# A change to a kernel

A Trainium2 kernel in raw Bass. Each change is traced through the code before it is run; then its result is given, and at the end why.

## The inputs

From the reference program:

~~~python
D_MODEL = 1024
BATCH = 1
SEQ = 512
DEPTH = 2
GRID_W = 64
CTX_LEN = 256
D_FF = 4 * D_MODEL
N_MOD = 6
MLA_HEADS = 8
QK_NOPE = 64
QK_ROPE = 32
QK_DIM = QK_NOPE + QK_ROPE
V_DIM = 64
MLA_WIDTH = MLA_HEADS * V_DIM
Q_LORA = 256
KV_LORA = 128
AXIS_DIM = QK_ROPE // 2
ROPE_THETA = 10000.0
Q_BLOCK = 128
SM_SCALE = 1.0 / math.sqrt(QK_DIM)
CONF_WIDTH = 256
CONF_K = 31
SC_WIDTH = 256
SC_K = 3
MIX_WIDTH = MLA_WIDTH + CONF_WIDTH + SC_WIDTH
Q_END = Q_LORA
KV_START = Q_END
KV_END = KV_START + KV_LORA
ROPE_END = KV_END + QK_ROPE
CONF_END = ROPE_END + 2 * CONF_WIDTH
IN_WIDTH = CONF_END + 3 * SC_WIDTH
EPS = 1e-6
DN_HEADS = 4
DN_DK = 128
DN_DV = 128
DN_CONV = 4
DN_CHUNK = 64
DN_WIDTH = DN_HEADS * DN_DV
POOL_WINDOWS = (2, 4, 8, 16)
POOL_GROUP = 128
POOL_WIDTH = POOL_GROUP * len(POOL_WINDOWS)
SA_HEADS = 4
SA_HEAD_DIM = 128
SA_WIDTH = SA_HEADS * SA_HEAD_DIM
IDX_HEADS = 4
IDX_DIM = 64
TOPK_MAX = 256
NORM_EPS = 1e-6
N_BRANCH = 3
BRANCH_WIDTH = 512
def setup_inputs(seed=0):
    out = dict(first_inputs(seed))
    for name, value in second_inputs(seed + 1).items():
        if name != "x":
            out[name + "_2"] = value
    return out
def setup_inputs(seed=0):
    import zlib
    import numpy as np
    out = dict(_drawn_inputs(seed))
    spreads = {}
    factors = {'g_q': 7.514,
     'conf_dw_b': 5.848,
     'conf_ln_g': 3.876,
     'conf_ln_b': 8.0,
     'norm_g_2': 3.262,
     'gate_b_2': 8.0,
     'dn_onorm_2': 8.0,
     'q_norm_2': 8.0,
     'k_norm_2': 8.0}
    for name, (base, spread) in spreads.items():
        noise = np.random.default_rng([zlib.crc32(name.encode()), seed]).standard_normal(out[name].shape)
        drawn = base * np.exp(spread * noise) if base else spread * noise
        out[name] = jnp.asarray(drawn.astype(out[name].dtype))
    for name, factor in factors.items():
        out[name] = (out[name] * factor).astype(out[name].dtype)
    return out
~~~

## The kernel

This version passes the check below. Parts that the changes do not touch are left out, as marked.

~~~python
import math
from contextlib import ExitStack
import numpy as np
import concourse.bass as bass
from concourse import mybir
L = 2
NH, QD = 8, 96
BIG = 1.0e30
SMALL = -3.0e38
MARK = -3.3e38
SM1 = 1.0 / math.sqrt(96.0)
SM2 = 128.0 ** -0.5
# ... lines 13 to 88 left out
def constants():
# ... lines 90 to 116 left out
    both = np.concatenate([ar, ac], 1)
# ... lines 118 to 127 left out
    def matmul(self, o, l, r, **k):
        COUNT[0] += 2 if l.dtype == mybir.dt.float32 else 1
        return self.e.matmul(o, l, r, **k)
# ... lines 131 to 137 left out
class Engine:
    def __init__(self, eng, sem, chain, task):
        self.eng, self.sem, self.chain, self.seen, self.task = eng, sem, chain, {}, task
    def wait(self, *toks):
        for t in toks:
            if t is None:
                continue
            if isinstance(t, list):
                self.wait(*t)
                continue
            sem, value = t
            if self.seen.get(sem.name, 0) < value:
                self.seen[sem.name] = value
                self.eng.wait_ge(sem.h, value)
    def __call__(self, make, *waits):
        self.wait(*waits)
        if self.chain:
            self.wait(self.last())
# ... lines 156 to 159 left out
    def quiet(self, make, *waits):
        self.wait(*waits)
        make(self.eng)
    def dma(self, make, sem, *waits):
        self.wait(*waits)
# ... lines 165 to 167 left out
    def last(self):
        return (self.sem, self.sem.n) if self.sem.n else None
# ... lines 170 to 202 left out
def program(nc, a_wbig, a_wmod, a_x, a_ctx, a_cv, a_cols1, a_cols2, a_rows2, a_const, a_out, stop=None):
    f32, f32r = mybir.dt.float32, mybir.dt.float32r
    ALU, ACT, AX = mybir.AluOpType, mybir.ActivationFunctionType, mybir.AxisListType
# ... lines 206 to 211 left out
    with ctx:
# ... lines 213 to 218 left out
        def sb(shape, dt=f32, stack=None):
# ... lines 220 to 222 left out
            for e_ in (V, A, G, S):
                e_.wait(*toks)
# ... lines 225 to 227 left out
        V, A, G, P, S = (Engine(e, sem(n), n in ("s_v", "s_a", "s_g"), task) for e, n in ((nc.vector, "s_v"), (nc.scalar, "s_a"), (nc.gpsimd, "s_g"),
                                                        (nc.tensor, "s_p"), (nc.sync, "s_s")))
        P.eng = Px(P.eng)
        X = sb([128, 4, 1024])
# ... lines 232 to 263 left out
        def pair():
            sm = task[0].small
            n = next(n for n in sm if n % 2 == 0 and n + 1 in sm and not busy[n] and not busy[n + 1])
            sm.remove(n)
            sm.remove(n + 1)
            sm += [n, n + 1]
# ... lines 270 to 275 left out
        def bank():
            sm = task[0].small
            n = next(n for n in sm if not busy[n])
            sm.remove(n)
            sm.append(n)
            busy[n] = True
            return BK[n], n, list(bfree[n])
        def free_bank(n, *toks):
            busy[n] = False
            bfree[n] = list(toks)
# ... lines 286 to 293 stand in the diff
                due += ratio
                while left and due >= 1.0:
                    due -= 1.0
                    task[0] = side
                    left = next(other, "end") != "end"
                task[0] = main
            task[0] = side
            side.small, side.spare = list(range(4, 8)), None
            if left:
                run(other)
            task[0] = main
            main.small = [4, 5, 6, 7]
            for k_, v_ in side.lasts.items():
                main.lasts[k_] = max(main.lasts.get(k_, v_), v_, key=lambda t: t[1])
# ... lines 308 to 313 left out
        def load_rest():
            for dst, src in ((XC[:, :, :], a_ctx), (cols2[:, :, :], a_cols2), (rows2[:, :, :], a_rows2),
                             (X[:, :, :], a_x)):
# ... lines 317 to 337 left out
        def release_raw(u, *toks):
            raw_free[u % NR] = list(toks)
            released.add(u)
# ... lines 341 to 345 left out
        def split(u):
# ... lines 347 to 353 left out
            t2 = G(lambda e: e.tensor_tensor(lo, raw, hi.bitcast(f32), ALU.subtract), parts[u], t1, w_free[s])
# ... lines 355 to 362 left out
        fill = {"work": iter(()), "rate": 0.0, "due": 0.0}
        def tick():
            fill["due"] += fill["rate"]
            while fill["due"] >= 1.0:
                fill["due"] -= 1.0
                next(fill["work"], None)
        def start_fill(work, rate):
            fill.update(work=work, rate=rate, due=0.0)
            next(work)
        def gap(n):
            if task[0] is main:
                for _ in range(n):
                    next(fill["work"], None)
        def end_fill():
            run(fill["work"])
            fill["rate"] = 0.0
        later = []
        def defer(f):
            later.append(f)
# ... lines 382 to 384 left out
        def gemm(key, mode, act, T, tiles, w, evac, ready):
# ... lines 386 to 389 left out
            for kh in range(tiles // 2):
# ... lines 391 to 397 left out
                for k in range(2):
                    kk = 2 * kh + k
                    P.wait(t1, t2, ready[kk] if isinstance(ready, dict) else ready)
                    for b in range(nb):
                        if kk == 0:
                            P.wait(gfree[task[0].gb[b]])
                        for n, (wp, ap) in enumerate(((hi3, aH), (hi3, aL), (lo3, aH))):
                            if mode == "TM":
                                lhs, rhs = ap[:, kk, 128 * b:128 * b + 128], wp[:, k, :]
                                out = GB[b][:, 0:w]
                            else:
                                lhs, rhs = wp[:, k, 128 * b:128 * b + 128], ap[:, kk, 0:T]
                                out = GB[b][:, 0:T]
                            first, final = kk == 0 and n == 0, kk == tiles - 1 and n == 2
                            def mm(e, out=out, lhs=lhs, rhs=rhs, first=first, final=final):
                                return e.matmul(out, lhs, rhs, start=first, stop=final)
# ... lines 414 to 427 left out
        def rstd(out, ss, n, inv, eps, *waits):
            t = V(lambda e: e.tensor_scalar(out, ss, inv, eps, ALU.mult, ALU.add), *waits)
            return G(lambda e: e.tensor_tensor(out, out, half[:, 0:n], ALU.pow), t)
        def sumsq(src, junk, out, *waits):
            return A(lambda e: e.activation(junk, src, ACT.Square, accum_out=out), *waits)
        t0 = G(lambda e: e.memset(half[:, :], -0.5))
        for e_ in (V, A, G, P):
            e_.wait(loaded)
        P.wait(t0)
# ... lines 437 to 440 left out
        def fence():
            toks = list(task[0].lasts.values())
            for e_ in (V, A, G, P):
                e_.wait(*toks)
        s_mod = [sem(f"s_mod{n}") for n in range(16)]
        modtok = {}
        def modulation(i, slots, lo, hi):
            sc = scope()
            ring = [sb([128, 8, 128], stack=sc) for _ in range(slots)]
            rows = [sb([2, 128], stack=sc) for _ in range(2)]
            free, used = [None] * slots, [None, None]
            got = {}
            bm = c1("b_mod", i)
            def load(j):
                if j < hi:
                    n = j % slots
                    src = a_wmod[(48 * i + j) * 131072:(48 * i + j + 1) * 131072].rearrange("(p n) -> p n", p=128)
                    dst = ring[n][:, :, :].rearrange("p k n -> p (k n)")
                    got[j] = S.dma(lambda e: e.dma_start(dst, src), s_mod[n], free[n])
            def turn(j, a):
                rw = rows[j % 2]
                B, bn, w0 = bank()
                P.wait(a, w0)
                used[j % 2] = P(lambda e: e.transpose(B[:, 0:2], rw[:, :], ident[0:2, 0:2]))
                t = A(lambda e: e.activation(MODS[i][:, j, :], B[:, 0:2], ACT.Identity, bias=bm[:, j:j + 1]),
                      used[j % 2])
                free_bank(bn, t)
                derived(i, j, t)
            for j in range(lo, lo + slots):
                load(j)
            yield
            for j in range(lo, hi):
                W, rw = ring[j % slots], rows[j % 2]
                B, bn, w0 = bank()
                P.wait(got[j], scv_ready, w0)
                for k in range(8):
                    def mm(e, k=k):
                        return e.matmul(B[0:2, 0:128], SCV[:, k, :], W[:, k, :], start=(k == 0), stop=(k == 7))
                    tok = P(mm) if k == 7 else P.quiet(mm)
                a = A(lambda e: e.activation(rw[:, :], B[0:2, 0:128], ACT.Copy), tok, used[j % 2])
                free_bank(bn, a)
                free[j % slots] = tok
                if j > lo:
                    turn(j - 1, last)
                    load(j - 1 + slots)
                last = a
                yield
            turn(hi - 1, last)
            sc.close()
# ... lines 490 to 500 left out
        def first_modulation():
# ... lines 502 to 505 left out
            got, free = {}, [None] * 16
# ... lines 507 to 514 left out
            for g in range(6):
                B, bn, w0 = bank()
                P.wait(scv_ready, w0)
                for j in range(4 * g, 4 * g + 4):
                    P.wait(got[j])
# ... lines 520 to 529 left out
                P.wait(a, w0)
# ... lines 531 to 540 left out
        def store_split(src, k, dst, tmp_free, *waits):
            h, l = dst
            t1 = V(lambda e: e.tensor_copy(h, src), *waits)
            t2 = G(lambda e: e.tensor_tensor(l, src, h.bitcast(f32), ALU.subtract), t1, *waits)
            return [t1, t2]
        def prep(x, nt, scale, shift, stk, afree):
            T = 128 * nt
            A.wait(afree)
# ... lines 549 to 557 left out
            tm = [sb([128, T], stack=stk) for _ in range(2)]
            xfree, tfree = [None, None], [[], []]
            ready = {}
            for k in range(8):
# ... lines 562 to 566 left out
                P.wait(a, w0)
# ... lines 568 to 577 left out
                else:
                    e1 = A(lambda e: e.activation(f[:, :], B[:, 0:T], ACT.Identity, bias=shift(k),
                                                  scale=scale(k)), tok, tfree[k % 2])
# ... lines 581 to 585 left out
        def row_of(col, stk, *waits):
            row = sb([128, 1024], stack=stk)
            Q, qn, w0 = pair()
            P.wait(w0, *waits)
            P.wait(modtok[0], modtok.get(1))
            for j in range(8):
                tok = P(lambda e: e.matmul(Q[:, 128 * j:128 * j + 128],
                                           col[:, j:j + 1].to_broadcast([128, 128]), ident, start=True, stop=True))
# ... lines 594 to 596 left out
        def residual(x, y, nt, row, trow, stk, ready):
# ... lines 598 to 603 left out
            tr = rstd(r, task[0].st[:, 0:nt], nt, 1.0 / 1024, 1e-6, tk)
            for t in range(nt):
                a = V(lambda e: e.scalar_tensor_tensor(y[:, t, :], y[:, t, :], r[:, t:t + 1], row[:, :],
                                                       ALU.mult, ALU.mult), tr, trow)
                V(lambda e: e.tensor_tensor(x[:, t, :], x[:, t, :], y[:, t, :], ALU.add), a)
        def rotate(dst, p1, p2, co, si, tmp, waits):
            d1, d2 = dst
            ta, tb, tc, td = tmp
            a = V(lambda e: e.tensor_tensor(ta, p1, co, ALU.mult), *waits)
            b = V(lambda e: e.tensor_tensor(tb, p2, si, ALU.mult))
            c = G(lambda e: e.tensor_tensor(tc, p2, co, ALU.mult), *waits)
            d = G(lambda e: e.tensor_tensor(td, p1, si, ALU.mult))
            u = V(lambda e: e.tensor_tensor(d1, ta, tb, ALU.subtract), a, b, c, d)
            return [u, V(lambda e: e.tensor_tensor(d2, tc, td, ALU.add), c, d)]
        def transposes(out, srcs, waits):
            P.wait(*waits)
            for j, (o, s_) in enumerate(zip(out, srcs)):
                f = (lambda e, o=o, s_=s_: e.transpose(o, s_, ident))
                if j < len(srcs) - 1:
                    P.quiet(f)
                else:
                    return P(f)
        def attention1(qtm, ktm, Vb, nk, nt, Z8, stk, finish, aside):
# ... lines 627 to 630 left out
            sm = task[0].st
# ... lines 632 to 636 left out
            def load_head(h, last):
# ... lines 638 to 642 left out
                got, at = [eq], eq
                for k0 in range(0, nk, 4):
# ... lines 645 to 651 left out
                    got.append(at)
                if h < 2:
                    for k0 in range(0, nk, 4):
# ... lines 655 to 659 left out
                        got.append(at)
                free_pair(qn, [at, eq])
                kq[h] = got
            def logits(u):
                h, t = divmod(u, nt)
                b, n, m = h % 2, u % 3, u % 2
                Q, qn, w0 = pair()
                P.wait(w0, kq[h])
                for j in range(2):
                    c0, cn = j * nh, min(nh, nk * 128 - j * nh)
                    tok = P(lambda e: e.matmul(Q[:, 512 * j:512 * j + cn], QT[b][:, 128 * t:128 * t + 128],
                                               KT[b][:, c0:c0 + cn], start=True, stop=True))
                free_h[b] = [tok]
# ... lines 673 to 679 stand in the diff
            def turned(u, job):
                Q, qn, te, rs, ri = job
                n, m = u % 3, u % 2
                tn = V(lambda e: e.reciprocal(ri, rs), te)
                tok = transposes([Q[:, 128 * j:128 * j + 128] for j in range(nk)],
                                 [PP[m][:, 128 * j:128 * j + 128] for j in range(nk)], [te])
                free_p[m] = tok
# ... lines 687 to 691 left out
            def valued(u, job):
# ... lines 693 to 695 left out
                P.wait(ev)
# ... lines 697 to 705 left out
            P.wait(A.last(), V.last(), G.last())
# ... lines 707 to 723 left out
        def mix1(i, s, x, nt, Z8, qtm, ktm, Vb, zT, zsc, last_ctx):
            T = 128 * nt
# ... lines 726 to 735 left out
            yield from gemm("zt", "TM", (AH, AL), T, 8, 416, ev_z, ready)
# ... lines 737 to 740 left out
            for t in range(nt):
                sumsq(z[:, t, 0:256], J[:, :], task[0].st[:, t:t + 1], A.last())
                tk = sumsq(z[:, t, 256:384], J[:, 0:128], task[0].st[:, 4 + t:5 + t], A.last())
# ... lines 744 to 746 left out
            a = rstd(rr[:, 0:nt], task[0].st[:, 0:nt], nt, 1.0 / 256, 1e-6, tk, V.last())
            b = rstd(rr[:, 4:4 + nt], task[0].st[:, 4:4 + nt], nt, 1.0 / 128, 1e-6, tk, V.last())
# ... lines 749 to 754 left out
            for j in range(3):
# ... lines 756 to 761 left out
                zr.append(A(lambda e: e.activation(zT[:, j, 0:T], B[:, 0:T], ACT.Copy, scale=sc), tok))
                free_bank(bn, zr[-1])
            kr = z[:, 0:nt, 384:416]
            if rope:
                kv = kr.rearrange("p t (h a c) -> p t h a c", h=2, a=2)
                tmp = [sb([128, nt, 2, 8], stack=sub) for _ in range(4)]
# ... lines 768 to 773 left out
            if not last_ctx:
# ... lines 775 to 780 left out
                rt = [sb([128, 8, 2, 8], stack=sub2) for _ in range(4)]
                U = sb([128, 2, T + 30], stack=sub2)
                H2 = sb([128, 2, T + 2], stack=sub2)
                for c in range(2):
                    G(lambda e: e.memset(U[:, c, 0:15], 0.0))
                    tz = G(lambda e: e.memset(U[:, c, T + 15:T + 30], 0.0))
# ... lines 787 to 807 left out
                for c in range(2):
                    G(lambda e: e.memset(H2[:, c, 0:1], 0.0))
                    tz = G(lambda e: e.memset(H2[:, c, T + 1:T + 2], 0.0))
# ... lines 811 to 833 left out
            if not last_ctx:
                us = [use("wq"), use("wq")]
                Wq = [RAW[u % NR][:, 0:768].rearrange("p (k n) -> p k n", k=2) for u in us]
                for t in range(nt):
                    Q, qn, w0 = pair()
                    P.wait(parts[us[0]], parts[us[1]], w0, zr)
# ... lines 840 to 857 left out
            for t in range(nt):
                Q, qn, w0 = pair()
                P.wait(parts[u], w0, zr)
# ... lines 861 to 879 left out
            def put(src, c0, t, *waits):
                B, bn, w0 = bank()
                tok = transposes([B[:, 128 * c:128 * c + 128] for c in range(4)],
                                 [src[:, 128 * c:128 * c + 128] for c in range(4)], [w0, *waits])
# ... lines 884 to 926 left out
            def finish(t, o):
                src = at[:, t, :]
                B, bn, w0 = bank()
                ss, rr_ = cst[:, t, 13:14], cst[:, t, 14:15]
# ... lines 931 to 957 left out
        def mlp(i, s, x, nt):
            T = 128 * nt
# ... lines 960 to 967 left out
            for g in range(4):
# ... lines 969 to 979 left out
                for hf in range(2):
                    def ev(b, B, tok, hf=hf, g=g):
# ... lines 982 to 984 left out
                        else:
                            ytok[(b, hf)] = V(lambda e: e.tensor_tensor(y, B[:, :], y, ALU.add), tok, ytok[(b, hf)])
# ... lines 987 to 989 left out
                    bfree = yield from gemm("w2", "TM", (BH, BL), T, 8, 512, ev, done)
# ... lines 991 to 993 left out
        def ln_rows():
            for i in range(L):
                B, bn, w0 = bank()
                P.wait(w0)
                for j, name in enumerate(("conf_ln_g", "conf_ln_b")):
                    for c in range(2):
                        col = c1(name, i)[:, c:c + 1].to_broadcast([128, 128])
# ... lines 1001 to 1004 left out
        def block1():
# ... lines 1006 to 1009 left out
            for e_ in (V, A, G):
                e_.wait((s_in, s_in.n))
            ln_rows()
            for i in range(L):
# ... lines 1014 to 1021 left out
                if i == 0:
# ... lines 1023 to 1026 left out
                    start_fill(modulation(0, 4, 24, 48), 0.2)
# ... lines 1028 to 1035 left out
                        own = scope()
                Z8 = sb([128, 2048], stack=own)
                qtm = sb([128, 4, 768], stack=own)
                zsc = scope()
                zT = sb([128, 3, 512], stack=zsc)
                ready = yield from mix1(i, 0, X, 4, Z8, qtm, ktm, Vb, zT, zsc, False)
                own.close()
                stk.close()
# ... lines 1044 to 1057 stand in the diff
                if stop == f"mlp{i}":
                    return
        def silu_psum(dst, B, tok, *waits):
            a = A(lambda e: e.activation(dst, B, ACT.Tanh, scale=0.5), tok, *waits)
            b = G(lambda e: e.tensor_scalar(dst, dst, 0.5, 0.5, ALU.mult, ALU.add), a)
            return V(lambda e: e.tensor_tensor(dst, B, dst, ALU.mult), b)
        hgb = []
        def gates(i, n, hf, GT, gt, ready, gfree_):
            bt = hgb[i][:, :]
            def ev_g(b, B, tok):
                c = A(lambda e: e.activation(GT[:, b, :], B, ACT.Tanh, scale=0.5,
                                             bias=bt[:, 8 * n + 4 * hf + b:8 * n + 4 * hf + b + 1]), tok,
                      gfree_.get(b))
                gt[b] = G(lambda e: e.tensor_scalar(GT[:, b, :], GT[:, b, :], 0.5, 0.5, ALU.mult, ALU.add), c)
                return [c]
            yield from gemm("gate", "FM", (AH, AL), 512, 8, 512, ev_g, ready)
        def branch(first, hf, GT, gt, M, Y, yready, mt):
            gf = {}
            def ev_b(b, B, tok):
# ... lines 1077 to 1081 left out
                gf[b] = mt[4 * hf + b] = V(lambda e: e.tensor_tensor(m, m, GT[:, b, :], ALU.add), a, mt[4 * hf + b])
# ... lines 1083 to 1085 left out
        def delta_in(i, F, ready):
            sub = scope()
            U = sb([128, 4, 515], stack=sub)
            tz = None
            for c in range(4):
                tz = G(lambda e: e.memset(U[:, c, 0:3], 0.0))
            cw = c2("conv_w_2", i).rearrange("p (c k) -> p c k", c=12)
            ufree = [None] * 4
# ... lines 1094 to 1112 stand in the diff
            flush()
# ... lines 1114 to 1120 stand in the diff
            gc = sb([128, 4, 4], stack=stk)
            ea = sb([128, 4], stack=stk)
            a = A(lambda e: e.activation(be[:, :, :], SM[:, :, 0:4], ACT.Tanh, scale=0.5))
            tbe = V(lambda e: e.tensor_scalar(be[:, :, :], be[:, :, :], 0.5, 0.5, ALU.mult, ALU.add), a)
            t = V(lambda e: e.tensor_tensor(gg[:, :, :], SM[:, :, 4:8],
                                            r2("dt_bias_2", i).unsqueeze(1).to_broadcast([128, 4, 4]), ALU.add))
            t = V(lambda e: e.tensor_scalar(gt[:, :, :], gg[:, :, :], -1.0, None, ALU.mult), t)
# ... lines 1128 to 1131 left out
            t = V(lambda e: e.scalar_tensor_tensor(gg[:, :, :], gg[:, :, :], 0.0, gt[:, :, :], ALU.max, ALU.add), c)
            t = V(lambda e: e.tensor_tensor(gg[:, :, :], gg[:, :, :],
                                            ea[:, :].unsqueeze(1).to_broadcast([128, 4, 4]), ALU.mult), t)
# ... lines 1135 to 1140 left out
            def h4(ap):
                return ap.rearrange("p (h n) -> p h n", h=4)
            def bc(col):
                return col.unsqueeze(2).to_broadcast([128, 4, 128])
            def mask(ap):
                return ap.unsqueeze(1).to_broadcast([128, 4, 128])
            def mm4(o, lhs, rhs, *waits):
                P.wait(*waits)
                for h in range(4):
                    def mm(e, h=h):
                        return e.matmul(o[:, 128 * h:128 * h + 128], lhs[:, h, :], rhs[:, h, :], start=True, stop=True)
                    tok = P(mm) if h == 3 else P.quiet(mm)
                return tok
            def turn4(o, src, *waits):
                return transposes([o[:, 128 * h:128 * h + 128] for h in range(4)], [src[:, h, :] for h in range(4)],
                                  list(waits))
            def rstd_g(out, ss, inv, *waits):
                t = G(lambda e: e.tensor_scalar(out, ss, inv, 1e-6, ALU.mult, ALU.add), *waits)
                return G(lambda e: e.tensor_tensor(out, out, half[:, 0:4], ALU.pow), t)
            St = h4(sb([128, 512], stack=stk)[:, :])
            state = [V(lambda e: e.memset(St, 0.0))]
            lev = con("lev").rearrange("p (s n) -> p s n", s=7)
            turn_of = [0]
            def chunk(n, D, s_):
                cs = slice(128 * n, 128 * n + 128)
                qT, kT, vb = (F[j][:, :, cs] for j in range(3))
                kn, T, Lm, LT, AT, TT, X = (D[j] for j in range(7))
# ... lines 1168 to 1171 left out
                C, b2, w0 = bank()
                tq = turn4(C, qT, w0)
                yield
                a = A(lambda e: e.activation(X, h4(B), ACT.Square), tk, prev)
                a = V(lambda e: e.tensor_reduce(s_[:, 0:4], X, AX.X, ALU.add), a)
                r = rstd_g(s_[:, 4:8], s_[:, 0:4], 1.0, a)
                c = A(lambda e: e.activation(AT, h4(C), ACT.Square), tq)
                c = V(lambda e: e.tensor_reduce(s_[:, 8:12], AT, AX.X, ALU.add), c)
                r2_ = rstd_g(s_[:, 12:16], s_[:, 8:12], 1.0, c)
                r2_ = G(lambda e: e.tensor_scalar(s_[:, 12:16], s_[:, 12:16], SM2, None, ALU.mult), r2_)
                tkn = V(lambda e: e.tensor_tensor(kn, h4(B), bc(s_[:, 4:8]), ALU.mult), r)
                free_bank(b1, tkn)
                tqn = V(lambda e: e.tensor_tensor(AT, h4(C), bc(s_[:, 12:16]), ALU.mult), r2_)
                free_bank(b2, tqn)
                B, b1, w0 = bank()
                P.wait(w0)
                for h in range(4):
                    tk = P(lambda e, h=h: e.matmul(B[:, 128 * h:128 * h + 128],
                                                   gg[:, n, h:h + 1].to_broadcast([128, 128]), con("ut"),
                                                   start=True, stop=True))
                C, b2, w0 = bank()
                tv = turn4(C, vb, w0)
                yield
                tgr = A(lambda e: e.activation(GR, h4(B), ACT.Copy), tk)
                free_bank(b1, tgr)
                tvb = V(lambda e: e.tensor_tensor(vb, h4(C), bc(be[:, n, :]), ALU.mult), tv, tbe)
# ... lines 1198 to 1201 left out
                a = G(lambda e: e.tensor_tensor(s_[:, 20:24], gl, gc[:, n, :], ALU.subtract), tgr, tgc)
# ... lines 1203 to 1206 left out
                C, b2, w0 = bank()
                tq = turn4(C, AT, w0, tqn)
                yield
                tkT = A(lambda e: e.activation(kT, h4(B), ACT.Copy), tk)
                free_bank(b1, tkT)
                tqT = A(lambda e: e.activation(qT, h4(C), ACT.Copy), tq)
                free_bank(b2, tqT)
                a = V(lambda e: e.tensor_tensor(X, mask(con("ml")), GR, ALU.subtract), tgr, tkn)
                a = V(lambda e: e.tensor_tensor(X, X, bc(gc[:, n, :]), ALU.add), a)
                a = A(lambda e: e.activation(X, X, ACT.Exp), a)
                a = V(lambda e: e.tensor_tensor(X, X, bc(be[:, n, :]), ALU.mult), a)
                B, b1, w0 = bank()
                tk = mm4(B, kT, kT, w0, tkT)
                C, b2, w0 = bank()
                tq = mm4(C, kT, qT, w0, tqT)
                yield
                tL = V(lambda e: e.tensor_tensor(Lm, h4(B), X, ALU.mult), tk, a)
                free_bank(b1, tL)
                a = V(lambda e: e.tensor_tensor(X, mask(con("mu")), GR, ALU.add), tL)
                a = V(lambda e: e.tensor_tensor(X, X, bc(gc[:, n, :]), ALU.subtract), a)
                a = A(lambda e: e.activation(X, X, ACT.Exp), a)
# ... lines 1228 to 1230 left out
                tAT = V(lambda e: e.tensor_tensor(AT, h4(C), X, ALU.mult), tq, a)
                free_bank(b2, tAT)
                tLT = A(lambda e: e.activation(LT, h4(B), ACT.Copy), tk)
                free_bank(b1, tLT)
                a = A(lambda e: e.activation(X, GR, ACT.Exp), tAT)
                tqg = V(lambda e: e.tensor_tensor(qT, qT, X, ALU.mult), a, tqT)
                t = V(lambda e: e.tensor_tensor(X, Lm, mask(lev[:, 0, :]), ALU.mult), tqg)
                tT = V(lambda e: e.tensor_tensor(T, mask(ident), X, ALU.subtract), t)
                tke = G(lambda e: e.tensor_tensor(Lm, kn, bc(s_[:, 16:20]), ALU.mult), tbg, tkn, tLT, t)
                B, b1, w0 = bank()
                tk = turn4(B, T, w0, tT)
                yield
                tTT = A(lambda e: e.activation(TT, h4(B), ACT.Copy), tk)
# ... lines 1244 to 1266 stand in the diff
                C, b2, w0 = bank()
                tq = mm4(C, Lm, TT, w0, tke)
                yield
                tu = A(lambda e: e.activation(T, h4(B), ACT.Copy), tk)
                free_bank(b1, tu)
                tw = A(lambda e: e.activation(X, h4(C), ACT.Copy), tq)
                free_bank(b2, tw)
# ... lines 1274 to 1276 left out
                tk = mm4(B, X, St, w0, tw, state[0])
                yield
                tv = V(lambda e: e.tensor_tensor(T, T, h4(B), ALU.subtract), tk, tu)
                free_bank(b1, tv)
                B, b1, w0 = bank()
                P.wait(w0, tqg, tv, tAT)
# ... lines 1283 to 1286 left out
                C, b2, w0 = bank()
                tk = mm4(C, LT, T, w0, tkd)
                yield
                a = V(lambda e: e.tensor_tensor(St, St, bc(s_[:, 24:28]), ALU.mult), to, tgl)
                state[0] = V(lambda e: e.tensor_tensor(St, St, h4(C), ALU.add), a, tk)
                free_bank(b2, state[0])
                turn_of[0] = n + 1
                a = A(lambda e: e.activation(X, h4(B), ACT.Square), to)
                a = V(lambda e: e.tensor_reduce(s_[:, 28:32], X, AX.X, ALU.add), a)
                r = rstd_g(s_[:, 32:36], s_[:, 28:32], 1.0 / 128, a)
                a = V(lambda e: e.tensor_tensor(X, h4(B), bc(s_[:, 32:36]), ALU.mult), r)
                free_bank(b1, a)
                B, b1, w0 = bank()
                tk = turn4(B, X, w0, a)
                yield
                assert len(za) >= 4
                a = V(lambda e: e.scalar_tensor_tensor(SZ[:, :, cs], h4(B), c2("dn_onorm_2", i)[:, 0:1],
                                                       SZ[:, :, cs], ALU.mult, ALU.mult), tk, za[0:4])
                free_bank(b1, a)
                za.append(a)
            def lane(ns):
                D = [h4(sb([128, 512], stack=stk)[:, :]) for _ in range(7)]
# ... lines 1309 to 1316 left out
        def pooling(i, SZ, ready):
# ... lines 1318 to 1321 left out
            for u_ in U2:
                tz = G(lambda e: e.memset(u_[:, 0:16], 0.0))
            pooled = {}
            pcs = con("pc").rearrange("p (g n) -> p g n", g=4)
            def ev(b, B, tok):
                U = U2[0]
                a = A(lambda e: e.activation(U[:, 16:528], B[:, :], ACT.Copy), tok, pooled.get(b - 1))
                src, w, t = U[:, :], 1, [a, tz]
                bufs = [W1, W2]
                for m in range(b + 1):
                    dst = bufs[m % 2]
                    t = V(lambda e, dst=dst, src=src, w=w: e.tensor_tensor(dst[:, 2 * w - 1:528], src[:, 2 * w - 1:528],
                                                                           src[:, w - 1:528 - w], ALU.add), t)
                    src, w = dst[:, :], 2 * w
                o = YT[:, b, :]
                t = V(lambda e, src=src, w=w: e.scalar_tensor_tensor(o[:, 16:512], src[:, 32:528], 1.0 / w,
                                                                     U[:, 32:528], ALU.mult, ALU.subtract), t)
                t1 = V(lambda e, src=src: e.tensor_tensor(o[:, 0:16], src[:, 16:32], pcs[:, b, :], ALU.mult), t)
                pooled[b] = V(lambda e: e.tensor_tensor(o[:, 0:16], o[:, 0:16], U[:, 16:32], ALU.subtract), t1)
# ... lines 1341 to 1343 left out
            def ev_z(b, B, tok):
                zt[b] = silu_psum(SZ[:, b, :], B[:, :], tok)
# ... lines 1346 to 1350 left out
            for b in range(4):
                B, bn, w0 = bank()
                tok = P(lambda e: e.matmul(B, W[:, b, :], YT[:, b, :], start=True, stop=True), parts[u], w0, pooled[b])
                t = V(lambda e: e.scalar_tensor_tensor(SZ[:, b, :], B, ps[:, b:b + 1], SZ[:, b, :],
# ... lines 1355 to 1357 left out
            release_raw(u, tok)
            stk.close()
            return zt
        def sparse_in(i, SM, SZ, KT, QT, VV, IQ, IK, wi, ready, ya):
            sub = scope()
            TMs = [sb([128, 4, 512], stack=sub) for _ in range(2)]
            rt = [sb([128, 5, 64], stack=sub) for _ in range(4)]
# ... lines 1365 to 1391 stand in the diff
                    B, bn, w0 = bank()
                    tk = transposes([B[:, 128 * t:128 * t + 128] for t in range(4)],
                                    [TM[:, t, 128 * h:128 * h + 128] for t in range(4)],
                                    [w0, [rots[key][b] for b in range(4)]])
                    a = A(lambda e: e.activation(dst[:, h, :], B, ACT.Copy), tk)
                    free_bank(bn, a)
            yield from heads("kc", TMs[0], "k_norm_2")
# ... lines 1399 to 1402 left out
            yield from gemm("vc", "TM", (AH, AL), 512, 8, 512, ev_v, ready)
# ... lines 1404 to 1406 left out
            for t in range(4):
                v = SM[:, t, 8:328].rearrange("p (h n) -> p h n", h=5)
                tmp = [x_[:, :, 0:32] for x_ in rt]
                ir = rotate((v[:, :, 0:32], v[:, :, 32:64]), v[:, :, 0:32], v[:, :, 32:64],
                            ric[:, t, :].unsqueeze(1).to_broadcast([128, 5, 32]),
                            ris[:, t, :].unsqueeze(1).to_broadcast([128, 5, 32]), tmp, [V.last(), G.last()])
            V(lambda e: e.tensor_scalar(wi, SM[:, :, 328:332], 1.0 / 16, None, ALU.mult))
            def ev_z(b, B, tok):
                return [silu_psum(SZ[:, b, :], B, tok, ya)]
            yield from gemm("zc", "FM", (AH, AL), 512, 8, 512, ev_z, ready)
            for h in range(5):
                B, bn, w0 = bank()
                tk = transposes([B[0:64, 128 * t:128 * t + 128] for t in range(4)],
                                [SM[:, t, 8 + 64 * h:72 + 64 * h] for t in range(4)], [w0, ir])
# ... lines 1421 to 1424 left out
        def sparse(i, SZ, KT, QT, VV, IQ, IK, wi, out):
            stk = scope()
            fence()
            sm = task[0].st
# ... lines 1429 to 1433 left out
            m8 = sm[:, 40:48]
            rlf, tbs = [None, None], {}
            def select(t):
# ... lines 1437 to 1441 left out
                for h in range(4):
# ... lines 1443 to 1450 left out
                    else:
                        acc = V(lambda e: e.scalar_tensor_tensor(sc[:, 0:nk], q[:, 0:nk], w_, sc[:, 0:nk],
                                                                 ALU.mult, ALU.add), a, acc)
# ... lines 1454 to 1464 left out
            def attend(t):
                nk, bias = 128 * (t + 1), biases[t % 2]
                cs = slice(128 * t, 128 * t + 128)
                for hp in range(2):
# ... lines 1469 to 1474 left out
                    mx, nm, rs, ri = (sm[:, 16 + 2 * j:18 + 2 * j] for j in range(4))
# ... lines 1476 to 1481 left out
                    for j in range(2):
                        te = A(lambda e: e.activation(PP[:, j, 0:nk], PP[:, j, 0:nk], ACT.Exp, bias=nm[:, j:j + 1],
                                                      scale=SM2, accum_out=rs[:, j:j + 1]), a)
# ... lines 1485 to 1495 left out
                    P.wait(w0, e_)
# ... lines 1497 to 1502 left out
                    a = V(lambda e: e.tensor_tensor(O[:, 256 * hp:256 * hp + 256].rearrange("p (h n) -> p h n", h=2),
                                                    B[:, 0:256].rearrange("p (h n) -> p h n", h=2),
                                                    ri.unsqueeze(2).to_broadcast([128, 2, 128]), ALU.mult),
# ... lines 1506 to 1511 left out
                ty = V(lambda e: e.tensor_tensor(SZ[:, :, cs], B.rearrange("p (h n) -> p h n", h=4), SZ[:, :, cs],
# ... lines 1513 to 1526 left out
        def to_branch(SZ, Y, waits):
            return {c: store_split(SZ[:, c, :], c, (Y[0][:, c, :], Y[1][:, c, :]), None, waits) for c in range(4)}
        def block2():
            first.close()
            for i in range(L):
                hgb.append(sb([128, 24]))
                t = V(lambda e: e.tensor_scalar(hgb[i][:, :], c2("gate_b_2", i), 0.5, None, ALU.mult))
                A.wait(t)
            for i in range(L):
# ... lines 1536 to 1538 left out
                SM = sb([128, 4, 332], stack=smc)
                SZ = sb([128, 4, 512], stack=base)
                wi = sb([128, 4, 4], stack=base)
                sub = scope()
                ready = prep(X, 4, lambda k: c2("norm_g_2", i)[:, k:k + 1], None, sub, [])
                def ev_s(b, B, tok):
                    return [A(lambda e: e.activation(SM[:, b, :], B[:, 0:332], ACT.Copy), tok)]
                yield from gemm("sm", "TM", (AH, AL), 512, 8, 332, ev_s, ready)
                sub.close()
                fsc = scope()
                F = [sb([128, 4, 512], stack=fsc) for _ in range(3)]
                yield from delta_in(i, F, ready)
                za, mt = [], {}
                def pool_part():
                    def ev_za(b, B, tok):
                        za.append(silu_psum(SZ[:, b, :], B, tok))
                        return [za[-1]]
                    yield from gemm("za", "FM", (AH, AL), 512, 8, 512, ev_za, ready)
                    sub, zsc = scope(), scope()
                    SZ1 = sb([128, 4, 512], stack=zsc)
                    pt = yield from pooling(i, SZ1, ready)
                    Y = [sb([128, 4, 512], f32r, sub) for _ in range(2)]
                    yr = to_branch(SZ1, Y, list(pt.values()))
                    zsc.close()
                    GT = sb([128, 4, 512], stack=sub)
                    gf = {}
                    for hf in range(2):
                        gt = {}
# ... lines 1567 to 1573 stand in the diff
                yra = to_branch(SZ, YA, za[-1:])
                asc = scope()
                KT, QT, VV = (sb([128, 4, 512], stack=asc) for _ in range(3))
                IQ, IK = sb([64, 4, 512], stack=asc), sb([64, 512], stack=asc)
                yield from sparse_in(i, SM, SZ, KT, QT, VV, IQ, IK, wi[:, :, :], ready, list(yra.values()))
                smc.close()
                yc = []
                g2 = {}
# ... lines 1582 to 1595 left out
                both(gate_part(), sparse(i, SZ, KT, QT, VV, IQ, IK, wi[:, :, :], yc), R2_)
                asc.close()
                Y = [sb([128, 4, 512], f32r, gsc) for _ in range(2)]
                yr = to_branch(SZ, Y, yc)
                for hf in range(2):
                    yield from branch(False, hf, g2[hf][0], g2[hf][1], M, Y, yr, mt)
                mr = {k: store_split(M[:, k, :], k, (AH[:, k, :], AL[:, k, :]), None, mt[k], P.last())
                      for k in range(8)}
                gsc.close()
                for hf in range(2):
                    def ev(b, B, tok):
                        xs = X[:, b, 512 * hf:512 * hf + 512]
                        return [V(lambda e: e.tensor_tensor(xs, xs, B, ALU.add), tok)]
                    yield from gemm("wout", "TM", (AH, AL), 512, 8, 512, ev, mr)
# ... lines 1610 to 1616 stand in the diff
            load_rest()
            for e_ in (V, A, G):
                e_.wait((s_in, s_in.n))
            while state["used"] < next(j for j, u in enumerate(units) if u[0] == "sm"):
                u = state["used"]
                state["used"] += 1
                release_raw(u, parts[u])
        if stop is None or stop[0] in "bl":
            run(block2())
        fence()
        s_out = sem("s_out")
        S.wait(V.last(), A.last(), G.last(), P.last())
        t = S.dma(lambda e: e.dma_start(a_out.rearrange("b (t p) d -> p (b t) d", p=128), X[:, :, :]), s_out)
        S.wait(t)
        for p in s_raw:
            if p.n:
                S.wait((p, p.n))
# ... lines 1634 to 1675 left out
~~~

## The check

Each version is built for the chip and then run in the instruction-level simulator with its race detector on. The run must end, and the outputs must be finite and agree with the reference within bounds. A version can fail by a data race, a semaphore race, a deadlock, NaN or inf, wrong values, a read of memory that it has not written, or a refusal by the build. The simulator fills memory that was never written with NaN and refuses most reads of bytes that still belong to an earlier tile.

## Change 1, to the kernel above

~~~diff
--- before.py
+++ after.py
@@ -286,8 +286,8 @@
         def run(gen):
             for _ in gen:
                 pass
-        def both(gen, other, ratio=1.0):
-            due, left = 0.0, True
+        def both(gen, other, ratio=1.0, late=0):
+            due, left = -ratio * late, True
             main.small = list(main.gb)
             side.lasts = dict(main.lasts)
             for _ in gen:
@@ -673,7 +673,7 @@
                 lg = Q.rearrange("p (a n) -> p a n", a=2)[:, :, 0:nh]
                 mx, nm, rs, ri = (sm[:, 32 + 4 * n + j:33 + 4 * n + j] for j in range(4))
                 a = V(lambda e: e.tensor_reduce(mx, lg, AX.XY, ALU.max), tok, free_s[n])
-                a = G(lambda e: e.tensor_scalar(nm, mx, -SM1, None, ALU.mult), a)
+                a = V(lambda e: e.tensor_scalar(nm, mx, -SM1, None, ALU.mult), a)
                 te = A(lambda e: e.activation(PP[m][:, :].rearrange("p (a n) -> p a n", a=2), lg, ACT.Exp,
                                               bias=nm, scale=SM1, accum_out=rs), a, free_p[m])
                 return Q, qn, te, rs, ri
@@ -1044,14 +1044,15 @@
                 stk = scope()
                 y = sb([128, 4, 1024], stack=stk)
                 row, trow = row_of(GPS[i][:, 0, :, 0], stk)
+                if i == 0:
+                    start_fill(modulation(1, 6, 0, 48), 0.0)
                 yt = yield from project("wo", 4, y, ready)
                 residual(X, y, 4, row, trow, stk, yt)
                 stk.close()
                 if stop == f"mix{i}":
                     return
                 if i == 0:
-                    end_fill()
-                    start_fill(modulation(1, 6, 0, 48), MR)
+                    fill["rate"] = MR
                     yield from mlp(i, 1, XC, 2)
                 yield from mlp(i, 0, X, 4)
                 end_fill()
@@ -1094,19 +1095,23 @@
             tmp, tfree = [sb([128, 512], stack=sub) for _ in range(2)], [None, None]
             for n, key in enumerate(("qa", "ka", "va")):
                 def ev(b, B, tok, n=n):
-                    f = F[n][:, b, :]
                     a = A(lambda e: e.activation(U[:, b, 3:515], B[:, :], ACT.Copy), tok, ufree[b])
-                    defer(lambda: rest(n, b, f, a))
+                    defer(lambda: conv(b, a))
+                    if b:
+                        defer(lambda: silu(b - 1))
+                    if b == 3:
+                        defer(lambda: silu(b))
                     return [a]
-                def rest(n, b, f, a):
-                    w = cw[:, 4 * n + b, :]
+                def conv(b, a, n=n):
+                    f, w = F[n][:, b, :], cw[:, 4 * n + b, :]
                     t = V(lambda e: e.tensor_scalar(f, U[:, b, 0:512], w[:, 0:1], None, ALU.mult), a, tz)
                     for k in range(1, 4):
                         t = V(lambda e, k=k: e.scalar_tensor_tensor(f, U[:, b, k:k + 512], w[:, k:k + 1], f,
                                                                     ALU.mult, ALU.add), t)
                     ufree[b] = t
-                    q = tmp[b % 2][:, :]
-                    c = A(lambda e: e.activation(q, f, ACT.Tanh, scale=0.5), t, tfree[b % 2])
+                def silu(b, n=n):
+                    f, q = F[n][:, b, :], tmp[b % 2][:, :]
+                    c = A(lambda e: e.activation(q, f, ACT.Tanh, scale=0.5), ufree[b], tfree[b % 2])
                     t = G(lambda e: e.tensor_scalar(q, q, 0.5, 0.5, ALU.mult, ALU.add), c)
                     tfree[b % 2] = V(lambda e: e.tensor_tensor(f, f, q, ALU.mult), t)
                 yield from gemm(key, "FM", (AH, AL), 512, 8, 512, ev, ready)
@@ -1114,7 +1119,6 @@
             sub.close()
         def delta(i, F, SM, SZ, za):
             stk = scope()
-            fence()
             be = sb([128, 4, 4], stack=stk)
             gg = sb([128, 4, 4], stack=stk)
             gt = sb([128, 4, 4], stack=stk)
@@ -1244,23 +1248,43 @@
                 free_bank(b1, tTT)
                 tx = None
                 for s in range(1, 7):
+                    w = 1 << s
+                    def part(ap, h, odd):
+                        return ap[:, h, :].rearrange("p (g t b) -> p g t b", t=2, b=w)[:, :, odd, :]
+                    def parts4(ap, odd):
+                        return ap.rearrange("p h (g t b) -> p h g t b", t=2, b=w)[:, :, :, odd, :]
+                    def dense(o, h=None):
+                        if h is None:
+                            return o[:, 0:256].rearrange("p (h g b) -> p h g b", h=4, b=w)
+                        return o[:, 64 * h:64 * h + 64].rearrange("p (g b) -> p g b", b=w)
+                    def mmh(o, lhs, rhs, odd, *waits):
+                        P.wait(*waits)
+                        for h in range(4):
+                            def mm(e, h=h):
+                                return e.matmul(dense(o, h), lhs[:, h, :], part(rhs, h, odd), start=True, stop=True)
+                            tok = P(mm) if h == 3 else P.quiet(mm)
+                        return tok
+                    tz = G(lambda e: e.memset(parts4(X, 1), 0.0), tx, tT)
                     B, b1, w0 = bank()
-                    tk = mm4(B, LT, T, w0, tLT, tT)
+                    tk = mmh(B, LT, T, 0, w0, tLT, tT)
                     yield
-                    tX = V(lambda e: e.tensor_tensor(X, h4(B), mask(lev[:, s, :]), ALU.mult), tk, tx)
+                    msk = lev[:, s, :].rearrange("p (g t b) -> p g t b", t=2, b=w)[:, :, 0, :]
+                    tX = V(lambda e: e.tensor_tensor(parts4(X, 0), dense(B),
+                                                     msk.unsqueeze(1).to_broadcast([128, 4, 64 // w, w]), ALU.mult),
+                           tk, tx, tz)
                     free_bank(b1, tX)
                     if s == 6:
                         tkd = G(lambda e: e.tensor_tensor(LT, kn, bc(s_[:, 20:24]), ALU.mult), tdg, tkn, tk)
                     B, b1, w0 = bank()
-                    tx = tk = mm4(B, X, TT, w0, tX, tTT)
+                    tx = tk = mmh(B, X, TT, 1, w0, tX, tTT)
                     if s < 6:
                         C, b2, w0 = bank()
-                        tx = mm4(C, TT, X, w0)
+                        tx = mmh(C, TT, X, 0, w0)
                     yield
-                    tTT = V(lambda e: e.tensor_tensor(TT, TT, h4(B), ALU.subtract), tk, tx)
+                    tTT = V(lambda e: e.tensor_tensor(parts4(TT, 1), parts4(TT, 1), dense(B), ALU.subtract), tk, tx)
                     free_bank(b1, tTT)
                     if s < 6:
-                        tT = V(lambda e: e.tensor_tensor(T, T, h4(C), ALU.subtract), tx)
+                        tT = V(lambda e: e.tensor_tensor(parts4(T, 0), parts4(T, 0), dense(C), ALU.subtract), tx)
                         free_bank(b2, tT)
                 B, b1, w0 = bank()
                 tk = mm4(B, TT, vb, w0, tTT, tvb)
@@ -1365,27 +1389,42 @@
             sq = sb([128, 512], stack=sub)
             sm = task[0].st
             rac, ras = (con(n_).rearrange("p (t n) -> p t n", t=4) for n_ in ("rac", "ras"))
-            rots = {}
+            rots, sqf, rtf = {}, [None] * 5, [None]
             def heads(key, TM, gname):
                 g = r2(gname, i).unsqueeze(1).to_broadcast([128, 4, 128])
                 rot = rots[key] = {}
+                got = {}
                 def ev(b, B, tok):
                     a = A(lambda e: e.activation(TM[:, b, :], B, ACT.Copy), tok)
-                    defer(lambda: rest(b, a))
+                    defer(lambda: squares(b, a))
+                    if b:
+                        defer(lambda: scaled(b - 1))
+                        defer(lambda: rotated(b - 1))
+                    if b == 3:
+                        defer(lambda: scaled(b))
+                        defer(lambda: rotated(b))
                     return [a]
-                def rest(b, a):
-                    a = A(lambda e: e.activation(sq[:, :], TM[:, b, :], ACT.Square), a, V.last())
-                    a = V(lambda e: e.tensor_reduce(sm[:, 0:4], sq[:, :].rearrange("p (h n) -> p h n", h=4), AX.X,
-                                                    ALU.add), a)
-                    r = rstd(sm[:, 8:12], sm[:, 0:4], 4, 1.0 / 128, 1e-6, a)
+                def squares(b, a):
+                    ss, rr_ = sm[:, 4 * b:4 * b + 4], sm[:, 16 + 4 * b:20 + 4 * b]
+                    a = A(lambda e: e.activation(sq[:, :], TM[:, b, :], ACT.Square), a, sqf[0])
+                    a = V(lambda e: e.tensor_reduce(ss, sq[:, :].rearrange("p (h n) -> p h n", h=4), AX.X, ALU.add),
+                          a)
+                    sqf[0] = a
+                    got[b] = rstd(rr_, ss, 4, 1.0 / 128, 1e-6, a, sqf[1 + b])
+                def scaled(b):
                     tm = TM[:, b, :].rearrange("p (h n) -> p h n", h=4)
-                    f = V(lambda e: e.tensor_tensor(tm, tm,
-                                                    sm[:, 8:12].unsqueeze(2).to_broadcast([128, 4, 128]), ALU.mult), r)
-                    a = V(lambda e: e.tensor_tensor(tm, tm, g, ALU.mult), f)
+                    rr_ = sm[:, 16 + 4 * b:20 + 4 * b]
+                    a = V(lambda e: e.tensor_tensor(tm, tm, rr_.unsqueeze(2).to_broadcast([128, 4, 128]), ALU.mult),
+                          got[b])
+                    sqf[1 + b] = a
+                    got[b] = V(lambda e: e.tensor_tensor(tm, tm, g, ALU.mult), a)
+                def rotated(b):
+                    tm = TM[:, b, :].rearrange("p (h n) -> p h n", h=4)
                     co = rac[:, b, :].unsqueeze(1).to_broadcast([128, 4, 64])
                     si = ras[:, b, :].unsqueeze(1).to_broadcast([128, 4, 64])
                     rot[b] = rotate((tm[:, :, 0:64], tm[:, :, 64:128]), tm[:, :, 0:64], tm[:, :, 64:128], co, si,
-                                    [x_[:, 0:4, :] for x_ in rt], [a, V.last(), G.last()])
+                                    [x_[:, 0:4, :] for x_ in rt], [got[b], rtf[0]])
+                    rtf[0] = rot[b]
                 yield from gemm(key, "TM", (AH, AL), 512, 8, 512, ev, ready)
             def turn_heads(key, TM, dst):
                 for h in range(4):
@@ -1567,7 +1606,7 @@
                         yield from gates(i, 1, hf, GT, gt, ready, gf)
                         gf = yield from branch(True, hf, GT, gt, M, Y, yr, mt)
                     sub.close()
-                both(pool_part(), delta(i, F, SM, SZ, za), R1)
+                both(pool_part(), delta(i, F, SM, SZ, za), R1, LATE)
                 fsc.close()
                 ysc = scope()
                 YA = [sb([128, 4, 512], f32r, ysc) for _ in range(2)]
@@ -1610,7 +1649,7 @@
                 base.close()
                 if stop == f"l{i}":
                     return
-        R1, R2_, MR = 1.0, 0.6, 0.1
+        R1, R2_, MR, LATE = 0.6, 0.6, 0.1, 8
         if stop != "b2only":
             run(block1())
         else:
~~~

### Trace

1. The hunks in order:
 - `both`: a `late` argument, and `due` starts at `-ratio * late`.
 - `attention1.logits`: `nm` moves from G to V; column of `sm`.
 - `block1`: `start_fill(modulation(1, 6, 0, 48), 0.0)` moves before `project`, and `end_fill()` there goes; a ring of 6 x 4 KiB and `s_mod[0..5]`.
 - `delta_in`: `rest(n, b, f, a)` becomes `conv(b, a, n=n)` and `silu(b, n=n)`; `U`, `tmp`, `F[0..2]`, `ufree`, `tfree`.
 - `delta`: the opening `fence()` is removed.
 - `chunk` levels 1 to 6: matmuls on half the columns, and a G memset of half of `X`.
 - `sparse_in.heads`: three deferred stages; `sm[:, 0:32]`, `sq`, `rt`.
 - The call `both(pool_part(), ..., R1, LATE)`, with R1 = 0.6 and LATE = 8.

2. `both`. `due` starts at -0.6 * 8 = -4.8. Each main step adds 0.6, so after nine steps it is 0.6, and after ten 1.2, and the side starts. `side.lasts` is still copied at the start. Could the side touch memory that main released in between? The visible waits `for e_ in (V, A, G, S): e_.wait(*toks)` sit on shared engines; the rest of the function holding them is left out. `assert len(za) >= 4` is reached late in a chunk, and a later side start only helps it.

3. `logits`. `mx` is written by V and then read by V. Does V wait for its own write? `a` is passed, and V is built with `chain` true (`n in ("s_v", "s_a", "s_g")`), so `self.wait(self.last())` is issued as well. The Trainium skill (VectorE, on DRAIN) says a same-engine read-after-write of a `[P,1]` value needs the semaphore; it is present. `te` waits `a`, which is now the V token of `nm`. Closed.

4. `block1`. Is `modulation(0, 4, 24, 48)` finished when `fill.update(work=...)` replaces it? Its generator needs the initial `next`, 24 loop trips, and one further `next` for `turn(hi - 1, last)` and `sc.close()`. The removed `end_fill()` guaranteed that. The callers of `tick` and `gap`, and lines 1028 to 1035, are left out, so the count cannot be formed. This stays an open risk. The early ring of 24 KiB beside `y` (16 KiB) and `row` (4 KiB) cannot be totalled either.

5. `delta_in`, by hand. In the passing code the `ev` of iteration n queues `lambda: rest(n, b, f, a)`: n is a default of `ev`, and f is computed in `ev`, so both are fixed when queued. The new code queues `lambda: conv(b, a)` and `lambda: silu(b - 1)`. Here b and a belong to that call of `ev`. The names `conv` and `silu`, however, are locals of `delta_in`, rebound on every trip of `for n, key in enumerate(("qa", "ka", "va"))`, and are looked up when the lambda runs. The default `n=n` belongs to the function object found at that moment.
 Question: does a queued lambda run after the names are rebound? `defer` only does `later.append(f)`. After the loop stands an explicit `flush()`, which is needed only if entries outlive the last `gemm`. By that structure, entries of `qa` remain when its `gemm` returns. The loop then executes `def ev`, `def conv` and `def silu` for n = 1, and only afterwards `yield from gemm("ka", ...)`. Any drain inside that `gemm` therefore finds the n = 1 functions. The exact drain line is among those left out (386 to 389, 391 to 397, 414 to 427).

6. The trips with numbers, if the queue drains in the next `gemm`.
 - n = 0: `ev` copies `qa` into `U[:, b, 3:515]` for b = 0..3 and queues conv 0, conv 1, silu 0, conv 2, silu 1, conv 3, silu 2, silu 3.
 - n = 1: the queue runs with the new `conv`: `f, w = F[1][:, b, :], cw[:, 4 + b, :]`. The q data go into `F[1]` with the k weights.
 - n = 2: the `ka` entries run with n = 2 and write `F[2]`.
 - After the loop, `flush()` runs the `va` entries with n = 2 and overwrites `F[2]`.
 `F[0]` then has no writer at all. If only the last blocks outlive a `gemm`, those blocks of `F[0]` have none. The tokens stay orderly (`ufree[b]` is set in `conv` before `silu` reads it), so nothing blocks the build.

7. Who reads `F[0]`? In `chunk`, `qT, kT, vb = (F[j][:, :, cs] for j in range(3))`, and `tq = turn4(C, qT, w0)` transposes all four heads of `F[0]` on P. `F` is allocated by `F = [sb([128, 4, 512], stack=fsc) for _ in range(3)]` just after `sub.close()` of the `prep` scratch and after `first.close()`. Its 8 KiB per tile is therefore likely to lie over bytes of older tiles. On virgin bytes it would read NaN, which would be the E variant.

8. Removed `fence()`. It also made P wait for V's last write of `F`. V, A and G are covered: `be` is written by A after A's own `SM` copies, and V's read of `SM` follows `tbe`, which waits `a`. For P, `turn4(C, qT, w0)` names only the bank token. Ten main steps may carry P past a `gfree` wait on a `za` token, which is a V token after the last `silu`; the yields of `gemm` are left out. A race here is possible, not shown.

9. `chunk` levels. For s = 1, w = 2 and g = 32; for s = 3, w = 8 and g = 8; for s = 6, w = 64 and g = 1. `dense(B)` covers 4 x 64 = 256 columns, all written by the four matmuls of 64. `Lm` is lower with rows on partitions, and the level mask pairs odd row blocks with even column blocks, so L*T is needed in even columns, (T*X)^T in odd ones and T*X in even ones, as written. Each operand has at most three free dims.
 Ordering: `tz` waits `tx, tT`, so P has finished with `X`; `tX` waits `tz`; the next matmul waits `tX`. At s = 6 `tx = tk`, and `T` is not updated, as before. The mask table itself is in `constants`, left out. Nothing fails here.

10. `heads`. `squares`, `scaled` and `rotated` are also looked up late, but each `heads(...)` call has its own frame and defines them once, so kc and qc do not mix. `sm` slots are 4b..4b+3 and 16+4b..19+4b, up to column 31. `sq` is rewritten after `sqf[0]`, the V reduce that read it. `rt` is rewritten after `rtf[0]`, the V tokens that read `tc` and `td`. The `rr_` of the second call waits `sqf[1 + b]`. Closed.

11. Weighing. The strongest fault is the late lookup of `conv` and `silu`: the printed `flush()` after the loop implies that entries outlive their `gemm`, and the rebinding then leaves `F[0]` without writes on every schedule. It is met at the first transpose of `qT`. The replaced fill in `block1` and the missing P wait in `delta` come after it as possibilities. The forecast is a read of bytes of `F[0]` that its tile never received, with NaN as the nearest alternative.

Verdict before the run: it reads memory that it has not written, or goes out of bounds (chance of passing: 8 in 100).

### Result

The version read memory that it had not written, or went out of bounds.

~~~text
RuntimeError: Attempt to read data for sbuf tensor t213_20480 (id: 218) accessed memory that's potentially conflicting with
  - t193_16872 (line 225, 
~~~

## Trying a fix

Steps 5 to 7 found this. The refused read of t213_20480 (id 218), likely F[1], meets bytes still belonging to the earlier t193_16872. The message is cut after "line 225, ". Capturing `conv` and `silu` when `ev` queues them restores each projection's own writes.

~~~diff
--- before.py
+++ after.py
@@ -1097,9 +1097,9 @@
                 def ev(b, B, tok, n=n):
                     a = A(lambda e: e.activation(U[:, b, 3:515], B[:, :], ACT.Copy), tok, ufree[b])
-                    defer(lambda: conv(b, a))
+                    defer(lambda conv=conv: conv(b, a))
                     if b:
-                        defer(lambda: silu(b - 1))
+                        defer(lambda silu=silu: silu(b - 1))
                     if b == 3:
-                        defer(lambda: silu(b))
+                        defer(lambda silu=silu: silu(b))
                     return [a]
                 def conv(b, a, n=n):
~~~

Each queued entry now keeps the functions whose default `n` matches its projection, so F[0], F[1] and F[2] each receive all four blocks in the queued order. No tile, token or wait is added. The remaining risks are the removed `fence()`, where P may lack a wait for V's writes of F, and the replaced fill in `block1`. Chance of passing: 72 in 100.

The patched version passed the check.

The pass confirms that binding the two functions when `ev` queues them is enough for this check; the patched version was not run on a chip. It cures the fault, adds no wait and keeps the split into `conv` and `silu`. That the bytes belong to `F[1]` stays likely only. Passing `n` as an argument from `ev` would serve too. No run tested the removed `fence()` or the early `start_fill` alone.

## Why change 1 failed

The rule comes from Python scoping in the printed code: a queued lambda looks up a name of the enclosing function when it runs, while a default such as `n=n` is fixed when its `def` or `lambda` executes. Before the change, `rest` was looked up late as well, but it took n, b, f and a as arguments, with n bound by `ev`'s own default, so a rebound `rest` did the same work.

On a chip (not run) the late lookup would leave blocks of q stale or without their `silu`, and would apply that work to the wrong `F`, so the values would be wrong there too.

The trace in hindsight. The cause was reached as well as the outcome. Step 5 decided it, and the pass with only the lookup changed bears it out. Step 11 overstates: that `F[0]` is left without writes "on every schedule" contradicts step 6, where only the last blocks may be left over. That the fault is met at the first transpose of `qT` is not shown either: if a block's `conv` ran under the old n and its `silu` under the new one, a Tanh in `silu` may read first. Steps 5 and 6 rested on unseen drain lines, and step 7's placement of `F` was a guess. The pass shows that some entries do run after the names are rebound, since otherwise the patch would change nothing; which entries these are stays unseen. The doubts of step 4 (replaced fill) and step 8 (removed `fence()`) concern lines the patched version keeps unchanged, and it passed; the simulator found no fault there, which settles nothing about a chip.

To carry over. When a lambda queued inside a loop uses a name that the loop rebinds, a function's name included, check whether that name is bound when queued or looked up when drained, whether the queue can outlive the trip, and whether the rebound value would do different work.
